# A change to a kernel

A Trainium2 kernel in raw Bass for eight cores. Each change is traced through the code before it is run; then its result is given, and at the end why.

## The reference

~~~python
import math
import jax, jax.numpy as jnp
from jax import lax
import numpy as np
D_MODEL = 1024
BATCH = 4
SEQ = 8192
DEPTH = 1
ATTN_HEADS = 8
HEAD_DIM = 64
ATTN_QK_WIDTH = ATTN_HEADS * 2 * HEAD_DIM
ATTN_V_WIDTH = ATTN_HEADS * 2 * HEAD_DIM
ATTN_WIDTH = ATTN_V_WIDTH
CONV_WIDTH = D_MODEL
CONV_K = 3
N_BRANCHES = 2
NUM_BUCKETS = 32
MAX_DISTANCE = 128
Q_BLOCK = 128
DEEPNORM_ALPHA = (2.0 * DEPTH) ** 0.25
DEEPNORM_BETA = (8.0 * DEPTH) ** -0.25
LN_EPS = 1e-5
RMS_EPS = 1e-5
NEG_INF = -1e30
IN_WIDTHS = [ATTN_QK_WIDTH, ATTN_QK_WIDTH, ATTN_V_WIDTH, ATTN_WIDTH,
             CONV_WIDTH, CONV_WIDTH, CONV_WIDTH, CONV_WIDTH]
IN_SPLITS = [int(s) for s in np.cumsum(IN_WIDTHS)[:-1]]
IN_TOTAL = int(sum(IN_WIDTHS))
kernel_name = "hybrid_diffattn_shortconv_gated_merge"
def layer_norm(x, gain=None, bias=None):
    xf = x.astype(jnp.float32)
    mu = jnp.mean(xf, axis=-1, keepdims=True)
    var = jnp.mean(jnp.square(xf - mu), axis=-1, keepdims=True)
    y = (xf - mu) * lax.rsqrt(var + LN_EPS)
    if gain is not None:
        y = y * gain.astype(jnp.float32) + bias.astype(jnp.float32)
    return y.astype(x.dtype)
def t5_bucket(rel):
    n = jnp.maximum(-rel, 0)
    max_exact = NUM_BUCKETS // 2
    is_small = n < max_exact
    nf = jnp.maximum(n, 1).astype(jnp.float32)
    large = max_exact + (jnp.log(nf / max_exact) / math.log(MAX_DISTANCE / max_exact)
                         * (NUM_BUCKETS - max_exact)).astype(jnp.int32)
    large = jnp.minimum(large, NUM_BUCKETS - 1)
    return jnp.where(is_small, n, large)
def diff_attention(q, k, v, lam, rel_bias):
    b_, s_, _ = q.shape
    nb = s_ // Q_BLOCK
    q = q * (HEAD_DIM ** -0.5)
    q = q.reshape(b_, nb, Q_BLOCK, ATTN_HEADS, 2, HEAD_DIM).transpose(1, 0, 3, 4, 2, 5)
    k = k.reshape(b_, s_, ATTN_HEADS, 2, HEAD_DIM).transpose(0, 2, 3, 1, 4)
    v = v.reshape(b_, s_, ATTN_HEADS, 2 * HEAD_DIM).transpose(0, 2, 1, 3)
    qpos = jnp.arange(s_, dtype=jnp.int32).reshape(nb, Q_BLOCK)
    kpos = jnp.arange(s_, dtype=jnp.int32)
    def block(args):
        q_blk, qp = args
        rel = kpos[None, :] - qp[:, None]
        bias = rel_bias[t5_bucket(rel)].astype(jnp.float32).transpose(2, 0, 1)
        s = jnp.einsum('bhiqd,bhikd->bhiqk', q_blk, k).astype(jnp.float32)
        s = s + bias[None, :, None]
        s = jnp.where((rel <= 0)[None, None, None], s, NEG_INF)
        p = jax.nn.softmax(s, axis=-1)
        a = p[:, :, 0] - lam * p[:, :, 1]
        return jnp.einsum('bhqk,bhkd->bhqd', a.astype(v.dtype), v)
    o = lax.map(block, (q, qpos))
    return o.transpose(1, 0, 3, 2, 4).reshape(b_, s_, ATTN_HEADS, 2 * HEAD_DIM)
def short_conv(bg, cg, xin, conv_w):
    v = cg * xin
    vp = jnp.pad(v, ((0, 0), (CONV_K - 1, 0), (0, 0)))
    s_ = v.shape[1]
    conv = conv_w[0] * vp[:, 0:s_] + conv_w[1] * vp[:, 1:s_ + 1] + conv_w[2] * vp[:, 2:s_ + 2]
    return bg * conv
def hybrid_layer(x, mod, w_in, lq1, lk1, lq2, lk2, subln_gain, rel_bias, conv_w,
                 w_branch, w_gate, b_gate, w_out, ln_gain, ln_bias, lambda_init):
    shift, scale, gate = jnp.split(mod, 3, axis=-1)
    u = layer_norm(x) * (1.0 + scale[:, None]) + shift[:, None]
    proj = jnp.einsum('bsd,de->bse', u, w_in)
    q, k, v, z_a, bg, cg, xin, z_c = jnp.split(proj, IN_SPLITS, axis=-1)
    lam = (jnp.exp(jnp.sum(lq1.astype(jnp.float32) * lk1.astype(jnp.float32)))
           - jnp.exp(jnp.sum(lq2.astype(jnp.float32) * lk2.astype(jnp.float32)))
           + lambda_init)
    o = diff_attention(q, k, v, lam, rel_bias).astype(jnp.float32)
    o = o * lax.rsqrt(jnp.mean(jnp.square(o), axis=-1, keepdims=True) + RMS_EPS)
    o = (o * subln_gain.astype(jnp.float32) * (1.0 - lambda_init)).astype(x.dtype)
    y_attn = o.reshape(x.shape[0], x.shape[1], ATTN_WIDTH) * jax.nn.silu(z_a)
    y_conv = short_conv(bg, cg, xin, conv_w) * jax.nn.silu(z_c)
    g_a, g_c = jnp.split(jax.nn.sigmoid(jnp.einsum('bsd,de->bse', u, w_gate) + b_gate), 2, axis=-1)
    merged = (g_a * jnp.einsum('bse,ed->bsd', y_attn, w_branch[0])
              + g_c * jnp.einsum('bse,ed->bsd', y_conv, w_branch[1]))
    out = jnp.einsum('bsd,de->bse', merged, w_out)
    return layer_norm(DEEPNORM_ALPHA * x + (1.0 + gate[:, None]) * out, ln_gain, ln_bias)
def setup_inputs(seed: int = 0) -> dict:
    key = jax.random.key(seed)
    ks = jax.random.split(key, 24)
    f32 = jnp.float32
    d = D_MODEL
    x = jax.random.normal(ks[0], (BATCH, SEQ, d), f32)
    c = jax.random.normal(ks[1], (BATCH, d), f32)
    w_ada = jax.random.normal(ks[2], (DEPTH, d, 3 * d), f32) * (d ** -0.5) * 0.1
    b_ada = jax.random.normal(ks[3], (DEPTH, 3 * d), f32) * 0.02
    col_scale = [1.0, 1.0, DEEPNORM_BETA, 1.0, 1.0, 1.0, DEEPNORM_BETA, 1.0]
    pieces = [jax.random.normal(kk, (DEPTH, d, wdt), f32) * (d ** -0.5) * sc
              for kk, wdt, sc in zip(jax.random.split(ks[4], len(IN_WIDTHS)), IN_WIDTHS, col_scale)]
    w_in = jnp.concatenate(pieces, axis=-1)
    lambda_q1 = jax.random.normal(ks[5], (DEPTH, HEAD_DIM), f32) * 0.1
    lambda_k1 = jax.random.normal(ks[6], (DEPTH, HEAD_DIM), f32) * 0.1
    lambda_q2 = jax.random.normal(ks[7], (DEPTH, HEAD_DIM), f32) * 0.1
    lambda_k2 = jax.random.normal(ks[8], (DEPTH, HEAD_DIM), f32) * 0.1
    subln_gain = 1.0 + 0.02 * jax.random.normal(ks[9], (DEPTH, 2 * HEAD_DIM), f32)
    rel_bias = jax.random.normal(ks[10], (NUM_BUCKETS, ATTN_HEADS), f32) * 0.3
    conv_w = jax.random.normal(ks[11], (DEPTH, CONV_K, CONV_WIDTH), f32) * (CONV_K ** -0.5)
    w_branch = jax.random.normal(ks[12], (DEPTH, N_BRANCHES, ATTN_WIDTH, d), f32) * (ATTN_WIDTH ** -0.5) * DEEPNORM_BETA
    w_gate = jax.random.normal(ks[13], (DEPTH, d, N_BRANCHES * d), f32) * (d ** -0.5)
    b_gate = jax.random.normal(ks[14], (DEPTH, N_BRANCHES * d), f32) * 0.1
    w_out = jax.random.normal(ks[15], (DEPTH, d, d), f32) * (d ** -0.5) * DEEPNORM_BETA
    ln_gain = 1.0 + 0.02 * jax.random.normal(ks[16], (DEPTH, d), f32)
    ln_bias = 0.02 * jax.random.normal(ks[17], (DEPTH, d), f32)
    return {"x": x, "c": c, "w_ada": w_ada, "b_ada": b_ada, "w_in": w_in,
            "lambda_q1": lambda_q1, "lambda_k1": lambda_k1, "lambda_q2": lambda_q2, "lambda_k2": lambda_k2,
            "subln_gain": subln_gain, "rel_bias": rel_bias, "conv_w": conv_w, "w_branch": w_branch,
            "w_gate": w_gate, "b_gate": b_gate, "w_out": w_out, "ln_gain": ln_gain, "ln_bias": ln_bias}
def reference(x, c, w_ada, b_ada, w_in, lambda_q1, lambda_k1, lambda_q2, lambda_k2,
              subln_gain, rel_bias, conv_w, w_branch, w_gate, b_gate, w_out, ln_gain, ln_bias):
    h = x
    for l in range(DEPTH):
        lambda_init = 0.8 - 0.6 * math.exp(-0.3 * l)
        mod = jnp.einsum('bd,de->be', c, w_ada[l]) + b_ada[l]
        h = hybrid_layer(h, mod, w_in[l], lambda_q1[l], lambda_k1[l], lambda_q2[l], lambda_k2[l],
                         subln_gain[l], rel_bias, conv_w[l], w_branch[l], w_gate[l], b_gate[l],
                         w_out[l], ln_gain[l], ln_bias[l], lambda_init)
    return h
~~~

## The kernel

This version passes the check below. Parts that the changes do not touch are left out, as marked.

~~~python
import math
from contextlib import ExitStack
import numpy as np
import concourse.bass as bass
import concourse.mybir as mybir
from concourse.bass_utils import run_bass_kernel_spmd
F32 = mybir.dt.float32
BF16 = mybir.dt.bfloat16
ALU = mybir.AluOpType
AF = mybir.ActivationFunctionType
AX = mybir.AxisListType
D = 1024
S = 8192
# ... lines 14 to 19 left out
NT = 8
def MM(out, lhsT, rhs, start=True, stop=True):
    return lambda e: e.matmul(out(), lhsT(), rhs(), start=start, stop=stop)
# ... lines 23 to 33 left out
def TT(out, in0, in1, op):
    return lambda e: e.tensor_tensor(out(), in0(), in1(), op)
# ... lines 36 to 39 left out
def STT(out, in0, scalar, in1, op0, op1):
    return lambda e: e.scalar_tensor_tensor(out(), in0(), scalar, in1(), op0, op1)
def CP(out, in_):
    return lambda e: e.tensor_copy(out(), in_())
class Pool:
    def __init__(self, name, units, aps, fifo=True):
        self.name, self.units, self.aps, self.fifo = name, units, aps, fifo
        self.queue, self.ptr = [], 0
class VB:
    __slots__ = ("pool", "slot", "nt", "nd", "ops", "base", "i")
    def __init__(self, pool):
        self.pool, self.slot, self.nt, self.nd = pool, None, 0, 0
        self.ops, self.base = [], []
        self.i = len(pool.queue)
        pool.queue.append(self)
    def ap(self):
        return self.pool.aps[self.slot]
class Op:
    __slots__ = ("engs", "dur", "fns", "dma", "deps", "nwait", "succ", "vbs", "fresh", "prio", "seq", "kind",
                 "pair", "gate", "eng", "start", "end", "idx", "need", "sem", "val", "prev", "lat", "done", "sched",
                 "nbytes", "deps0")
class Graph:
# ... lines 62 to 68 left out
    def op(self, engs, dur, fns, reads=(), writes=(), prio=5, kind="x", nbytes=0, lat=0.0):
# ... lines 70 to 72 left out
        o.fns = fns if isinstance(fns, list) else [fns]
        o.dma = o.engs[0] == "sp"
        o.prio, o.seq, o.kind, o.nbytes, o.lat = prio, len(self.ops), kind, nbytes, lat
        o.pair, o.gate, o.succ, o.sched, o.done = None, 0.0, [], False, False
        o.need, o.sem, o.val, o.prev, o.idx = False, None, None, 0, 0
        deps, seen, fresh, vbs = [], set(), [], []
        wset = list(dict.fromkeys(writes))
        ws = set(wset)
# ... lines 81 to 111 left out
        o.deps, o.fresh, o.vbs = deps, fresh, vbs
# ... lines 113 to 124 left out
    def dma(self, out, in_, reads=(), writes=(), prio=5, nbytes=65536):
        return self.op("sp", 0.43, (lambda e: e.dma_start(out=out(), in_=in_())), reads, writes, prio, "dma", nbytes)
# ... lines 127 to 135 left out
def hpop(h):
    top = h[0]
    last = h.pop()
# ... lines 139 to 152 left out
def simulate(g, nunits=200):
# ... lines 154 to 176 left out
    st = {"fi": 0, "si": 0, "pi": 0, "fil": 0.0, "mode": "x", "dma": 0.0}
# ... lines 178 to 180 left out
        if o.kind in ("F", "S", "PV"):
# ... lines 182 to 212 left out
        for vb, s_ in taken:
# ... lines 214 to 284 left out
    def pick(e, t):
# ... lines 286 to 296 left out
        _, o, a = best
# ... lines 298 to 307 left out
    while fin < total:
# ... lines 309 to 318 left out
        first = True
        while evs and (first or evs[0][0] <= t + 1e-9):
            ev = hpop(evs)
            first = False
# ... lines 323 to 348 left out
def emit(nc, es, order):
# ... lines 350 to 391 left out
    def mk(e):
        def body(eng):
            waited = {}
            for o in by.get(e, ()):
# ... lines 396 to 404 left out
                for k, (sem, val) in w.items():
                    if waited.get(k, 0) < val:
# ... lines 407 to 415 left out
            if e == "sp":
                for i, sem in enumerate(dsems):
# ... lines 418 to 456 left out
def build_nc():
    nc = bass.Bass("TRN2", target_bir_lowering=False, dynamic_dma_scratch_size=1024)
    def din(name, shape, dt=F32):
        return nc.dram_tensor(name, list(shape), dt, kind="ExternalInput").ap()
    x_all = din("x_all", [S, D])
    x_own = din("x_own", [4096, D])
# ... lines 463 to 481 left out
    out = nc.dram_tensor("out", [4096, D], F32, kind="ExternalOutput").ap()
    def scr(name, shape, dt):
        return nc.dram_tensor(name, list(shape), dt, kind="Internal")
    kT_scr = scr("kT_scr", [8, NT, 128, 1024], BF16).ap()
    v_scr = scr("v_scr", [8, NT, 128, 8, 128], BF16).ap()
    q_scr = scr("q_scr", [NT, 8, 128, 512], BF16).ap()
    uT_scr = scr("uT_scr", [NT, 128, 8, 512], BF16).ap()
# ... lines 489 to 495 stand in the diff
        g = Graph()
        def sb(name, shape, dt=F32):
            return es.enter_context(nc.sbuf_tensor(name, list(shape), dt))
        def mkpool(name, n, shape, dt=F32, fifo=True):
            ts = [sb(f"{name}{i}", shape, dt) for i in range(n)]
            return Pool(name, [((name, i),) for i in range(n)], [t[:] for t in ts], fifo)
        PS = [es.enter_context(nc.psum_tensor(f"ps{i}", [128, 1024], F32)) for i in range(4)]
        PSB = [p.bitcast(BF16) for p in PS]
        bank = [PS[b // 2][:, (b % 2) * 512:(b % 2 + 1) * 512] for b in range(8)]
        bankb = [PSB[b // 2][:, (b % 2) * 1024:(b % 2) * 1024 + 512] for b in range(8)]
# ... lines 506 to 519 stand in the diff
        G1h = sb("G1h", [128, D])
        LGT = sb("LGT", [128, 4, 512])
        lg_rep = LGT[:, 0:2].rearrange("p a b -> p (a b)")
        lb_rep = LGT[:, 2:4].rearrange("p a b -> p (a b)")
        lv = sb("lv", [128, 4, 64])
        lsm = sb("lsm", [128, 8])
        neglam = sb("neglam", [128, 1])
        gain04 = sb("gain04", [128, 1])
        hmask = sb("hmask", [128, 128])
        vh = sb("vh", [128, 8, 128])
        convw = sb("convw", [128, 24])
# ... lines 531 to 537 left out
        PX = mkpool("X", 2, [128, D])
        PST = mkpool("ST", 2, [128, 1024])
        PXN = mkpool("XN", 8, [128, D], BF16)
        PSM = mkpool("SM", 6, [128, 16])
        UT = sb("UT", [128, 8, 2, 8, 64], BF16)
        BIG = sb("BIG", [128, 4, 8, 512], BF16)
        PBIG = Pool("BIG", [(("BIG", i, 0), ("BIG", i, 1)) for i in range(4)], [BIG[:, i] for i in range(4)])
        PUT = Pool("UT", [tuple(("UT", i) for i in range(8)), tuple(("BIG", i, o) for i in (2, 3) for o in range(2))],
                   [UT[:], BIG[:, 2:4].rearrange("p a b c -> p (a b c)").rearrange(
                       "p (k o t s) -> p k o t s", k=8, o=2, t=8)])
        PUT1 = Pool("UT", PUT.units[:1], PUT.aps[:1])
# ... lines 549 to 554 stand in the diff
        PVS = mkpool("VS", 3, [128, 512], BF16)
        PBT = sb("PBT", [128, 8, 2, 512], BF16)
        PPB = Pool("PB", [(("PB", i),) for i in range(8)], [PBT[:, i] for i in range(8)])
        QST = sb("QST", [128, 7, 2, 512], BF16)
        PQS = Pool("QS", [(("QS", i),) for i in range(7)], [QST[:, i] for i in range(7)])
        POE = mkpool("OE", 3, [128, 2, 512])
        PTH = mkpool("TH", 4, [128, 512], fifo=False)
        PHS = mkpool("HS", 7, [128, 24])
        PON = mkpool("ON", 2, [128, 512], BF16)
        TAT = sb("TAT", [128, 7, 528])
        PTA = Pool("TA", [(("TA", i),) for i in range(7)], [TAT[:, i] for i in range(7)])
        PX0 = Pool("X0", list(PX.units) + [(("PB", i), ("PB", i + 1)) for i in (0, 2, 4, 6)] +
# ... lines 567 to 591 left out
        def A(t):
            return lambda: t
        SEQ = {}
        def ld(t, src, key, prio=0, nb=65536, after=()):
            g.dma(A(t), A(src), reads=list(after), writes=[(key, 0)], prio=prio, nbytes=nb)
        ld(ccol[:], c_col, "ccol", nb=4096)
        ld(ident_f[:], ident_in, "ident_f")
        g.op("dve", 0.2, CP(A(ident[:]), A(ident_f[:])), [("ident_f", 0)], [("ident", 0)], 0)
        ld(bac[:], b_ada_col, "bac", nb=8192)
        ld(rba[0:32, :], rel_bias, "rba0", nb=1024)
        ld(nrb[:], rb31, "nrb", nb=4096)
        def memset(t, v, key, n=0.2):
            g.op("dve", n, (lambda e: e.memset(t, v)), [], [(key, 0)], 0)
        memset(rba[32:33, :], -30000.0, "rba1")
# ... lines 606 to 614 stand in the diff
            return vb.ap().bitcast(F32)
        def ada():
            rows_ = [pse() for _ in range(4)]
            for k in range(8):
                w = bigvb()
                def wv(n, w=w):
                    return lambda: w.ap().rearrange("p a b -> p (a b)").bitcast(F32)[:, n * 512:(n + 1) * 512]
                g.dma((lambda w=w: w.ap().rearrange("p a b -> p (a b)").bitcast(F32)), A(w_ss[k]), writes=[(w, 0), ("ada", k)],
                      prio=1, nbytes=1 << 20)
                for n in range(4):
                    g.op("pe", 0.9, MM((lambda vb=rows_[n]: bank[vb.ap()][0:1, :]), A(ccol[:, k:k + 1]), wv(n),
                                       start=(k == 0), stop=(k == 7)), [(w, 0), ("ccol", 0)], [(rows_[n], 0)],
                         kind="F")
            cvb = pse()
            for n in (2, 3, 0, 1):
# ... lines 630 to 632 left out
                fns = [MM((lambda b=4 * n + i_: bank[cvb.ap()][:, b:b + 1]),
# ... lines 634 to 639 left out
        def ln_block(src, pr=6, px=None):
            xb, xn, sm = VB(px or PX), VB(PXN), VB(PSM)
# ... lines 642 to 648 left out
            g.op("dve", 0.1, TS(lambda: sm.ap()[:, 14:15], lambda: sm.ap()[:, 13:14], LN_EPS, None, ALU.add),
                 [(sm, 2)], [(sm, 3)], pr)
            g.op("pool", 0.55, TT(lambda: sm.ap()[:, 14:15], lambda: sm.ap()[:, 14:15], A(mhalf[:, 0:1]), ALU.pow),
                 [("mhalf", 0)], [(sm, 3)], pr)
            g.op("dve", 0.81, (lambda e: e.tensor_scalar(xn.ap(), xb.ap(), sm.ap()[:, 12:13], sm.ap()[:, 14:15],
                                                         ALU.subtract, ALU.mult)),
                 [(xb, 0), (sm, 2), (sm, 3)], [(xn, 0)], pr)
            return xn
        def ln_tile(j, ts=range(8)):
            SEQ.setdefault(("xn", j), []).extend(
                [ln_block(x_all[(8 * j + t) * 128:(8 * j + t + 1) * 128, :], 2 if j < 2 else 6, PX0 if j < 2 else PX)
                 for t in ts])
# ... lines 661 to 669 stand in the diff
                if name[0] == "wo":
                    def v2(f):
                        return lambda: f().rearrange("p (k c) -> p k c", k=2)
                    gs = G1h[:, name[1] * 512:(name[1] + 1) * 512]
                    g.op("dve", 1.25, TT(v2(w.ap), v2(s_.ap), A(gs.unsqueeze(1).broadcast_to([128, 2, 512])), ALU.mult),
                         [(s_, 0), ("G1h", name[1])], [(w, 0)], 4)
                else:
                    flex((0.98, 0.70), ACTV(w.ap, s_.ap, AF.Copy), CP(w.ap, s_.ap), [(s_, 0)], [(w, 0)], 4)
# ... lines 678 to 684 stand in the diff
            def f(e):
                return fa(e) if o.eng == "act" else fd(e)
            o.fns = [f]
            return o
        def fevac(dst, src, reads, writes, prio=2, scale=None, durs=(0.6, 0.69)):
            if scale is None:
                flex(durs, ACTV(dst, src, AF.Copy), CP(dst, src), reads, writes, prio)
            else:
                flex(durs, ACTV(dst, src, AF.Copy, scale=scale), TS(dst, src, scale, None, ALU.mult),
                     reads, writes, prio)
        def fgroup(vb, mms, reads):
            step = 2
            for i in range(0, len(mms), step):
                sub = mms[i:i + step]
                rd = []
                for r in reads[i:i + step]:
                    rd += r
                g.op("pe", sum(m[1] for m in sub), [m[0] for m in sub], rd, [(vb, 0)], kind="F")
        def pse():
            return VB(PSE if SEQ.get("wide") else PSF)
        def mm8(lhs, rhs, reads, n=512):
            vb = pse()
            mms, rds = [], []
# ... lines 708 to 713 left out
        def wcol(w):
            return lambda k: (lambda: w.ap()[:, k * 128:(k + 1) * 128])
        def t_groups(j, halves=(0, 1)):
# ... lines 717 to 720 left out
            for hf in halves:
                for k in range(8):
                    vb = pse()
                    fns = [TR((lambda vb=vb, b=b: bankb[vb.ap()][:, b * 128:(b + 1) * 128]),
                              (lambda x=xns[4 * hf + b], k=k: x.ap()[:, k * 128:(k + 1) * 128]), A(ident[:]))
                           for b in range(4)]
                    g.op("pe", 0.24, fns, [(xns[4 * hf + b], 0) for b in range(4)] + [("ident", 0)], [(vb, 0)],
                         kind="F")
                    def o_(k=k, hf=hf):
                        return uT.ap()[:, k, :, hf * 4:(hf + 1) * 4, :].rearrange("p o t s -> p t o s")
                    def i_(vb=vb):
# ... lines 732 to 736 left out
            if 1 in halves:
                g.dma(A(uT_scr[j]), (lambda: uT.ap()[:, :, 0].rearrange("p k t s -> p k (t s)")),
                      reads=[(uT, k, hf) for k in range(8) for hf in range(2)], writes=[("uTs", j)], prio=4,
                      nbytes=1 << 20)
        def k_group(m, js):
            w = wunit(("k", m))
            for j in js:
                uT = SEQ["uT", j]
                ks = VB(PKS0 if j < 2 else PKS)
# ... lines 746 to 752 left out
        def v_group(hc, ws, j, parts=(0, 1, 2, 3)):
# ... lines 754 to 779 left out
        def attention(j):
            slots_all = SEQ.setdefault("slots", [])
            for h in range(8):
                q = VB(PQ)
                g.dma(q.ap, A(q_scr[j, h]), reads=[("q", j, h)], writes=[(q, 0)], prio=1, nbytes=1 << 17)
                pvb = VB(PSV)
                sums = []
                first = [True]
                for c in range(j + 1):
# ... lines 789 to 803 left out
                    for si, pieces in enumerate(slots):
                        last = c == j and si == 4
                        ps, pb = VB(PSS), VB(PPB)
                        fns, dur = [], 0.0
# ... lines 808 to 824 left out
                        for (t, lo, hi, dl, mk_) in pieces:
# ... lines 826 to 829 left out
                            def pa(pb=pb, dl=dl, w_=w_):
# ... lines 831 to 834 left out
                        fns, dur = [], 0.0
# ... lines 836 to 846 left out
                        if c < j:
                            if si % 2 == 1:
                                qa = VB(PQS)
# ... lines 850 to 855 left out
                                elif si == 7:
# ... lines 857 to 859 left out
                                    while len(sums) > 1 and (sums[-1][0] == sums[-2][0] or c == j - 1):
                                        lv_, a_ = sums.pop()
                                        acc_add(sums[-1][1], a_)
                                        sums[-1] = (max(lv_, sums[-1][0]) + 1, sums[-1][1])
                        elif si == 0 and sums:
                            acc_add(pb, sums[0][1])
                        elif si > 0:
                            for (t, lo, hi, dl, mk_) in pieces:
                                n = hi - lo
                                def da(d=pbs[0], lo=lo, hi=hi):
                                    return d.ap()[:, :, lo:hi]
                                def sa(pb=pb, dl=dl, n=n):
                                    return pb.ap()[:, :, dl:dl + n]
# ... lines 873 to 918 stand in the diff
            sq = VB(PTH)
            def hl(i_):
                return lambda: sq.ap().bitcast(BF16)[:, i_ * 512:(i_ + 1) * 512]
            g.op("act", 0.6, ACTV(hl(0), (lambda: oe.ap()[:, 0, :]), AF.Square), [(oe, 0)], [(sq, 0)], 4)
            g.op("dve", 0.69, TT((lambda: oe.ap()[:, 1, :]), (lambda: oe.ap()[:, 0, :]), (lambda: oe.ap()[:, 0, :]),
                                 ALU.mult), [(oe, 0)], [(oe, 1)], 4)
            g.op("dve", 0.69, TT(hl(1), (lambda: oe.ap()[:, 1, :]), hl(0), ALU.subtract), [(oe, 1), (sq, 0)],
                 [(sq, 1)], 4)
            sv = VB(PSF)
            fns = [MM((lambda f=f: bank[sv.ap()][:, f:f + 1]),
                      (lambda f=f, i_=i_: hl(i_)().rearrange("p (q f) -> p q f", f=4)[:, :, f]),
                      A(ones_b[:, 0:1]), start=(i_ == 0), stop=(i_ == 1)) for f in range(4) for i_ in range(2)]
            g.op("pe", 0.5, fns, [(sq, 0), (sq, 1), ("ones_b", 0)], [(sv, 0)], kind="SQ", prio=1)
            g.op("dve", 0.15, STT((lambda: hs.ap()[:, 16:20]), (lambda: bank[sv.ap()][:, 0:4]), 1.0 / 128.0,
# ... lines 933 to 951 stand in the diff
            g.dma(A(o_scr[j][:, h, :]), on.ap, reads=[(on, 0)], writes=[("o", j, h)], prio=3, nbytes=1 << 17)
        def uview(vb, k):
            return lambda: vb.ap()[:, k, :]
        def conv_items(j):
            st = {}
            def begin():
                st["u"] = bigvb()
                SEQ["up", j] = st["u"]
                g.dma((lambda: st["u"].ap()), A(uT_scr[j]), reads=[("uTs", j)], writes=[(st["u"], 0)], prio=2,
                      nbytes=1 << 20)
# ... lines 962 to 968 left out
            def cx(cb):
# ... lines 970 to 972 left out
                cs = VB(PTA)
# ... lines 974 to 982 left out
                if j == 0:
                    uh = SEQ["uh"]
                    vb = VB(PSF)
                    mms, rds = [], []
# ... lines 987 to 1027 left out
            items = []
# ... lines 1029 to 1039 left out
        def merge_items(j):
            st = {}
            def za(m):
# ... lines 1043 to 1056 left out
                oT = st["o"]
# ... lines 1058 to 1072 left out
            def gb(m):
                if m == 0:
                    st["m"] = bigvb()
                tha = gate("ga", m, m)
                thc = gate("gc", 8 + m, m)
                st["th"] = (tha, thc)
            def br(m):
                tha, thc = st["th"]
                branch("pa", st["o"], tha, m)
                branch("pc", SEQ["yc", j], thc, m)
                mT = st["m"]
# ... lines 1084 to 1100 stand in the diff
                    g.op("dve", 0.75, STT(rv, (lambda cs=cs: xo.ap()[:, cs]), ALPHA, bf(vb), ALU.mult, ALU.add),
                         [(xo, 0), (vb, 0)], [(rr, hc)], 2)
                    g.op("dve", 0.665, (lambda e, hc=hc, rv=rv: e.bn_stats(sm.ap()[:, hc * 6:(hc + 1) * 6], rv())),
                         [(rr, hc)], [(sm, hc)], 4)
                g.op("dve", 0.21, (lambda e: e.bn_aggr(sm.ap()[:, 12:14], sm.ap()[:, 0:12])),
                     [(sm, 0), (sm, 1)], [(sm, 2)], 4)
                g.op("dve", 0.1, TS(lambda: sm.ap()[:, 14:15], lambda: sm.ap()[:, 13:14], LN_EPS, None, ALU.add),
                     [(sm, 2)], [(sm, 3)], 4)
                g.op("pool", 0.55, TT(lambda: sm.ap()[:, 14:15], lambda: sm.ap()[:, 14:15], A(mhalf[:, 0:1]), ALU.pow),
                     [("mhalf", 0)], [(sm, 3)], 4)
                g.op("dve", 1.22, (lambda e: e.scalar_tensor_tensor(rr.ap(), rr.ap(), sm.ap()[:, 12:13], lg_rep,
                                                                    ALU.subtract, ALU.mult)),
                     [(sm, 2), (SEQ["lg"], 0)], [(rr, 0), (rr, 1)], 4)
                g.op("dve", 1.22, (lambda e: e.scalar_tensor_tensor(rr.ap(), rr.ap(), sm.ap()[:, 14:15], lb_rep,
                                                                    ALU.mult, ALU.add)),
                     [(sm, 3), (SEQ["lg"], 1)], [(rr, 0), (rr, 1)], 4)
                g.dma(A(out[r0:r0 + 128, :]), rr.ap, reads=[(rr, 0), (rr, 1)], writes=[("out", r0)], prio=3,
                      nbytes=1 << 19)
# ... lines 1119 to 1155 stand in the diff
            if j == NT - 1:
# ... lines 1157 to 1164 stand in the diff
            fts = [VB(POE), VB(POE)]
            def ft_(h):
                return fts[h // 4].ap().rearrange("p a b -> p (a b)").bitcast(BF16).rearrange(
                    "p (h n) -> p h n", h=4)
            g.dma((lambda: aug.ap()[0:33, 0:512]), A(a_aug), writes=[(aug, 0)], prio=1)
            g.op("dve", 0.1, TS(A(nrb[:]), A(nrb[:]), -1.0, None, ALU.mult), [], [("nrb", 0)], 0)
            g.op("dve", 1.2, CP((lambda: rbrep.ap()[0:33].rearrange("p a (h n) -> p (a h) n", h=4)),
                                A(rba[:, :].unsqueeze(2).broadcast_to([33, 8, 128]))),
                 [("rba0", 0), ("rba1", 0)], [(rbrep, 0)], 0)
            for h in range(8):
                vb = pse()
                g.op("pe", 0.9, MM(bf(vb), (lambda h=h: rbrep.ap()[0:33, h // 4, (h % 4) * 128:(h % 4 + 1) * 128]),
# ... lines 1177 to 1182 stand in the diff
                        qd = 2 * o + io
# ... lines 1184 to 1196 stand in the diff
            late = [("modc", 7)]
            ld(lv[:], lamv, "lv", prio=1, after=late)
            ld(gain04[:], gain_col, "gain04", prio=1, nb=512, after=late)
            g.op("dve", 0.1, TS(A(gain04[:]), A(gain04[:]), 0.5 * (1.0 - LAMBDA_INIT), None, ALU.mult), [],
                 [("gain04", 0)], 1)
            g.op("dve", 0.3, TT(A(lv[:, 0, :]), A(lv[:, 0, :]), A(lv[:, 1, :]), ALU.mult), [], [("lv", 0)], 1)
            g.op("dve", 0.3, TT(A(lv[:, 2, :]), A(lv[:, 2, :]), A(lv[:, 3, :]), ALU.mult), [], [("lv", 0)], 1)
# ... lines 1204 to 1217 left out
        def halo_t():
# ... lines 1219 to 1221 left out
            for hf in range(2):
                vb = pse()
                fns = [TR((lambda vb=vb, b=b: bankb[vb.ap()][:, b * 128:(b + 1) * 128]),
# ... lines 1225 to 1232 left out
        def gate_g1():
# ... lines 1234 to 1236 left out
            for hc in range(2):
                vb = pse()
                for kq in range(2):
# ... lines 1240 to 1242 left out
                    for kk in range(4):
                        k = kq * 4 + kk
                        g.op("pe", 0.9, MM(bf(vb), (lambda k=k: cr.ap()[:, k * 128:(k + 1) * 128]),
                                           (lambda w=w, kk=kk: w.ap().rearrange("p a b -> p (a b)").bitcast(F32)[
                                               :, kk * 512:(kk + 1) * 512]),
                                           start=(k == 0), stop=(k == 7)), [(w, 0), (cr, 0)], [(vb, 0)], kind="F")
                cs = slice(hc * 512, (hc + 1) * 512)
                g.op("dve", 0.7, TT(A(G1h[:, cs]), bf(vb), (lambda cs=cs: bg_.ap()[:, cs]), ALU.add),
                     [(vb, 0), (bg_, 0)], [("G1h", hc)], 2)
                g.op("dve", 0.5, TS(A(G1h[:, cs]), A(G1h[:, cs]), 1.0, 0.5, ALU.add, ALU.mult), [], [("G1h", hc)], 4)
        nslots = [8 * (8 * j + 5) for j in range(NT)]
# ... lines 1254 to 1260 stand in the diff
            r = (lo + hi) / 2
            if sum(max(0.0, r * n_ - k_) for n_, k_ in zip(nslots, kvq)) < ab_total:
                lo = r
            else:
# ... lines 1265 to 1271 stand in the diff
        vw = [v_weights(0)]
        ln_tile(0, range(4, 8))
        vw.append(v_weights(1))
        ln_tile(1)
        lam()
        for j in range(2):
            if j == 1:
                SEQ["wide"] = False
            for hf in range(2):
# ... lines 1281 to 1286 stand in the diff
            q_group(m, (0, 1))
        SEQ["st"] = PST
        late_consts()
        ab = []
        for j in range(NT):
            mi = merge_items(j)
            ne = NE * (j == NT - 1)
# ... lines 1294 to 1345 left out
def make_in_maps(inp):
# ... lines 1347 to 1397 left out
    for half in range(2):
        sft = 64 * (2 * half - 1)
        a = np.zeros((33, 512), np.float32)
        for qd, base_n in enumerate((0, 128, sft, 128 + sft)):
# ... lines 1402 to 1409 left out
    for core in range(NCORES):
        b, half = core // 2, core % 2
        xb = x[b].reshape(64, 2, 64, D)
        x_own = np.ascontiguousarray(xb[:, half].reshape(4096, D))
# ... lines 1414 to 1434 left out
def kernel(**inputs):
# ... lines 1436 to 1440 left out
    outp = np.empty((4, S, D), np.float32)
    for core in range(NCORES):
        b, half = core // 2, core % 2
# ... lines 1444 to 1446 left out
~~~

## The check

Each version is built for the chip and then run in the instruction-level simulator with its race detector on. The run must end, and the outputs must be finite and agree with the reference within bounds. A version can fail by a data race, a semaphore race, a deadlock, NaN or inf, wrong values, a read of memory that it has not written, or a refusal by the build. The simulator fills memory that was never written with NaN and refuses most reads of bytes that still belong to an earlier tile.

## Change 1, to the kernel above

~~~diff
--- before.py
+++ after.py
@@ -489,7 +489,6 @@
     o_scr = scr("o_scr", [NT, 128, 8, 512], BF16).ap()
     w_bf = scr("w_bf", [NU, 128, 1024], BF16).ap()
     m_scr = scr("m_scr", [8 * 4 * MSTR], BF16)
-    l_scr = scr("l_scr", [NT, 8, 2, 512], F32).ap()
     rho_scr = scr("rho_scr", [NT, 8, 128, 4], F32)
     s_scr = scr("s_scr", [NT, 8, 128, 4], F32)
     with ExitStack() as es:
@@ -506,14 +505,13 @@
         PSS = Pool("PSS", [(0, 1), (2, 3)], [PS[0][:], PS[1][:]], fifo=True)
         PSV = Pool("PSV", [(4, 5)], [PS[2][:]], fifo=True)
         PSF = Pool("PSF", [(6,), (7,)], [6, 7], fifo=False)
-        PSA = Pool("PSA", [(b,) for b in range(6)], [0, 1, 2, 3, 4, 5], fifo=False)
         PSE = Pool("PSE", [(b,) for b in (6, 7, 4, 5, 0, 1, 2, 3)], [6, 7, 4, 5, 0, 1, 2, 3], fifo=False)
         def bf(vb):
             return lambda: bank[vb.ap()]
         ident_f = sb("ident_f", [128, 128])
         ident = sb("ident", [128, 128], BF16)
         ones_b = sb("ones_b", [128, 1], BF16)
-        onesAB = sb("onesAB", [128, 2, 128], BF16)
+        ones_f = sb("ones_f", [128, 128])
         mhalf = sb("mhalf", [128, 4])
         modc = sb("modc", [128, 16])
         scale1 = sb("scale1", [128, 8])
@@ -549,6 +547,8 @@
         PW = mkpool("W", 11, [128, 1024], BF16)
         PK = mkpool("K", 4, [128, 1024], BF16)
         PV_ = mkpool("V", 4, [128, 8, 128], BF16)
+        PWT = Pool("WT", list(PK.units) + list(PV_.units),
+                   list(PK.aps) + [a.rearrange("p t d -> p (t d)") for a in PV_.aps])
         PQ = mkpool("Q", 3, [128, 512], BF16)
         PKS = mkpool("KS", 3, [128, 8, 2, 64], BF16)
         PQS_ = mkpool("QB", 4, [128, 512], BF16)
@@ -606,9 +606,7 @@
         memset(ones_b[:], 1.0, "ones_b")
         memset(mhalf[:], -0.5, "mhalf")
         memset(one_f[:], 1.0, "one_f")
-        memset(onesAB[:], 0.0, "onesz")
-        g.op("dve", 0.1, (lambda e: e.memset(onesAB[:, 0, 0:64], 1.0)), [("onesz", 0)], [("onesA", 0)], 0)
-        g.op("dve", 0.1, (lambda e: e.memset(onesAB[:, 1, 64:128], 1.0)), [("onesz", 0)], [("onesB", 0)], 0)
+        memset(ones_f[:], 1.0, "ones_f")
         def bigvb():
             return VB(PBIG)
         def f32view(vb):
@@ -661,9 +659,9 @@
         uses = {}
         def wunit(name):
             u = UID[name]
-            w = VB(PW)
+            w = VB(PWT if SEQ.get("tail") else PW)
             uses[u] = n = uses.get(u, 0) + 1
-            first = 2 if name[0] in ("k", "v", "q") else 1
+            first = 2 if name[0] == "v" else 1
             if n <= first:
                 s_ = VB(SEQ.get("st", PST))
                 g.dma(s_.ap, A(wpk[u]), reads=[SEQ.get("after", ("ada", 5))], writes=[(s_, 0)], prio=2, nbytes=1 << 19)
@@ -678,7 +676,7 @@
                 if n == first:
                     g.dma(A(w_bf[u]), w.ap, reads=[(w, 0)], writes=[("wbf", u)], prio=4, nbytes=1 << 18)
             else:
-                g.dma(w.ap, A(w_bf[u]), reads=[("wbf", u)], writes=[(w, 0)], prio=2, nbytes=1 << 18)
+                g.dma(w.ap, A(w_bf[u]), reads=[("wbf", u)] + ([("attn", 0)] if SEQ.get("tail") else []), writes=[(w, 0)], prio=2, nbytes=1 << 18)
             return w
         def flex(durs, fa, fd, reads, writes, prio):
             o = g.op(("act", "dve"), durs, None, reads, writes, prio)
@@ -873,46 +871,50 @@
                                 g.op("dve", 0.16 + n / 960.0, TT(da, da, sa, ALU.add), [(pb, 0)], [(pbs[0], 0)], 3)
                     if c == j:
                         sums = [pbs[0]]
-                lvb, le = VB(PSF), VB(PTH)
-                nsum = len(sums)
-                for i, qa in enumerate(sums):
-                    fns = [MM(bf(lvb), A(onesAB[:, mp, :]), (lambda qa=qa, mp=mp: qa.ap()[:, mp, :]),
-                              start=(i == 0 and mp == 0), stop=(i == nsum - 1 and mp == 1)) for mp in range(2)]
-                    rd = [(qa, 0), ("onesA", 0), ("onesB", 0)]
-                    if i == 0:
-                        rd += [(x, 0) for x in sums[1:]]
-                    g.op("pe", 0.431, fns, rd, [(lvb, 0), (le, 1)] if i == 0 else [(lvb, 0)], kind="L", prio=1)
-                head_norm(j, h, pvb, lvb, le)
+                lvb, qa = VB(PSF), sums[0]
+                fns = [MM((lambda i_=i_: bank[lvb.ap()][:, i_:i_ + 1]),
+                          (lambda i_=i_: qa.ap()[:, i_ // 4, :].rearrange("p (q f) -> p q f", f=4)[:, :, i_ % 4]),
+                          A(ones_b[:, 0:1])) for i_ in range(8)]
+                g.op("pe", 0.5, fns, [(qa, 0), ("ones_b", 0)], [(lvb, 0)], kind="L", prio=1)
+                head_norm(j, h, pvb, lvb)
         def pair_add(dst, a, b):
             g.op("dve", 0.69, TT(dst.ap, a.ap, b.ap, ALU.add), [(a, 0), (b, 0)], [(dst, 0)], 3)
         def acc_add(dst, a):
             g.op("dve", 0.69, TT(dst.ap, dst.ap, a.ap, ALU.add), [(a, 0)], [(dst, 0)], 3)
-        def head_norm(j, h, pvb, lvb, le):
+        def spread(hs, c0, key):
+            dg, vb = VB(PTH), VB(PSF)
+            g.op("dve", 0.69, TT((lambda: dg.ap().rearrange("k (p f) -> k p f", f=4)),
+                                 A(ident_f[:].unsqueeze(2).broadcast_to([128, 128, 4])),
+                                 (lambda: hs.ap()[:, c0:c0 + 4].unsqueeze(1).broadcast_to([128, 128, 4])), ALU.mult),
+                 [(hs, key), ("ident_f", 0)], [(dg, 0)], 0)
+            g.op("pe", 0.95, MM(bf(vb), A(ones_f[:]), dg.ap), [(dg, 0), ("ones_f", 0)], [(vb, 0)], kind="BC", prio=0)
+            return vb, bf(vb)
+        def head_norm(j, h, pvb, lvb):
+            end = j == NT - 1 and h == 7
             oe, hs = VB(POE0 if j < 2 else POE), VB(PHS)
             for mp in range(2):
                 fevac((lambda mp=mp: oe.ap()[:, mp, :]), (lambda mp=mp: pvb.ap()[:, mp * 512:(mp + 1) * 512]),
                       [(pvb, 0)], [(oe, mp)], prio=1)
-            fevac((lambda: le.ap()[0:65, :]), (lambda: bank[lvb.ap()][0:65, :]), [(lvb, 0)], [(le, 0)], prio=1)
+            g.op("dve", 0.15, CP((lambda: hs.ap()[:, 0:8]), (lambda: bank[lvb.ap()][:, 0:8])), [(lvb, 0)], [(hs, 0)], 1)
             key = (j, h)
-            g.dma(A(l_scr[j, h]), (lambda: le.ap()[0:65:64, :]), reads=[(le, 0)], writes=[("l",) + key], prio=0,
-                  nbytes=4096)
-            g.dma((lambda: hs.ap()[:, 0:8].rearrange("p (m f) -> p m f", m=2)),
-                  A(l_scr[j, h].rearrange("m (p f) -> p m f", f=4)), reads=[("l",) + key], writes=[(hs, 0)], prio=0,
-                  nbytes=4096)
             g.op("dve", 0.2, (lambda e: e.reciprocal(hs.ap()[:, 8:12], hs.ap()[:, 4:8])), [(hs, 0)], [(hs, 1)], 4)
             g.op("dve", 0.15, (lambda e: e.scalar_tensor_tensor(hs.ap()[:, 8:12], hs.ap()[:, 0:4], neglam[:, 0:1],
                                                                hs.ap()[:, 8:12], ALU.mult, ALU.mult)),
                  [(hs, 0), ("neglam", 0)], [(hs, 1)], 4)
-            g.dma(A(rho_scr.ap()[j, h]), (lambda: hs.ap()[:, 8:12]), reads=[(hs, 1)], writes=[("rho",) + key], prio=0,
-                  nbytes=4096)
-            rb = VB(PTH)
             off = (j * 8 + h) * 512
-            g.dma(rb.ap, A(bass.AP(rho_scr, off, [[0, 128], [1, 512]])), reads=[("rho",) + key], writes=[(rb, 0)],
-                  prio=0, nbytes=1 << 18)
+            if end:
+                rb, rba_ = spread(hs, 8, 1)
+            else:
+                g.dma(A(rho_scr.ap()[j, h]), (lambda: hs.ap()[:, 8:12]), reads=[(hs, 1)], writes=[("rho",) + key],
+                      prio=0, nbytes=4096)
+                rb = VB(PTH)
+                rba_ = rb.ap
+                g.dma(rb.ap, A(bass.AP(rho_scr, off, [[0, 128], [1, 512]])), reads=[("rho",) + key],
+                      writes=[(rb, 0)], prio=0, nbytes=1 << 18)
             g.op("dve", 0.15, (lambda e: e.scalar_tensor_tensor(hs.ap()[:, 12:16], hs.ap()[:, 0:4], RMS_EPS,
                                                                hs.ap()[:, 0:4], ALU.mult, ALU.mult)),
                  [(hs, 0)], [(hs, 2)], 4)
-            g.op("dve", 0.69, TT((lambda: oe.ap()[:, 1, :]), (lambda: oe.ap()[:, 1, :]), rb.ap, ALU.mult),
+            g.op("dve", 0.69, TT((lambda: oe.ap()[:, 1, :]), (lambda: oe.ap()[:, 1, :]), rba_, ALU.mult),
                  [(rb, 0)], [(oe, 1)], 4)
             g.op("dve", 0.69, TT((lambda: oe.ap()[:, 0, :]), (lambda: oe.ap()[:, 0, :]), (lambda: oe.ap()[:, 1, :]),
                                  ALU.add), [(oe, 1)], [(oe, 0)], 4)
@@ -933,19 +935,20 @@
                                   (lambda: hs.ap()[:, 12:16]), ALU.mult, ALU.add), [(hs, 2), (sv, 0)], [(hs, 3)], 1)
             g.op("pool", 1.0, TT((lambda: hs.ap()[:, 20:24]), (lambda: hs.ap()[:, 16:20]), A(mhalf[:]), ALU.pow),
                  [(hs, 3), ("mhalf", 0)], [(hs, 4)], 4)
+            if end:
+                sbv, sba = spread(hs, 20, 4)
+                def last():
+                    ot = SEQ["oT", j]
+                    g.op("dve", 0.75, STT((lambda: ot.ap()[:, h, :]), (lambda: oe.ap()[:, 0, :]), gain04[:, 0:1],
+                                          sba, ALU.mult, ALU.mult),
+                         [(oe, 0), (sbv, 0), ("gain04", 0)], [(ot, h)], 0)
+                SEQ["last"] = last
+                return
             g.dma(A(s_scr.ap()[j, h]), (lambda: hs.ap()[:, 20:24]), reads=[(hs, 4)], writes=[("s",) + key], prio=0,
                   nbytes=4096)
             sbv = VB(PTH)
             g.dma(sbv.ap, A(bass.AP(s_scr, off, [[0, 128], [1, 512]])), reads=[("s",) + key], writes=[(sbv, 0)],
                   prio=0, nbytes=1 << 18)
-            if j == NT - 1 and h == 7:
-                def last():
-                    ot = SEQ["oT", j]
-                    g.op("dve", 0.75, STT((lambda: ot.ap()[:, h, :]), (lambda: oe.ap()[:, 0, :]), gain04[:, 0:1],
-                                          sbv.ap, ALU.mult, ALU.mult),
-                         [(oe, 0), (sbv, 0), ("gain04", 0)], [(ot, h)], 4)
-                SEQ["last"] = last
-                return
             on = VB(PON)
             g.op("dve", 0.75, STT(on.ap, (lambda: oe.ap()[:, 0, :]), gain04[:, 0:1], sbv.ap, ALU.mult, ALU.mult),
                  [(oe, 0), (sbv, 0), ("gain04", 0)], [(on, 0)], 4)
@@ -1084,17 +1087,19 @@
                 g.op("dve", 0.7, TT((lambda: mT.ap()[:, m, :]), (lambda: tha.ap()[:, 0:512]),
                                     (lambda: thc.ap()[:, 0:512]), ALU.add), [(tha, 0), (thc, 0)], [(mT, m)], 4)
             def outp(a):
+                tail = j == NT - 1
+                SEQ["tail"] = tail
                 if a == 0:
                     st["wo"] = [[wunit(("wo", hc, q)) for q in range(4)] for hc in range(2)]
                 mT = st["m"]
-                xo, rr, sm = VB(PST), VB(PX), VB(PSM)
+                xo, rr, sm = VB(PX0 if tail else PST), VB(PX0 if tail else PX), VB(PSM)
                 r0 = j * 512 + a * 128
-                g.dma(xo.ap, A(x_own[r0:r0 + 128, :]), writes=[(xo, 0)], prio=2, nbytes=1 << 19)
+                g.dma(xo.ap, A(x_own[r0:r0 + 128, :]), reads=[("attn", 0)] if tail else [], writes=[(xo, 0)], prio=2, nbytes=1 << 19)
                 for hc in range(2):
                     ws = st["wo"][hc]
                     vb = mm8((lambda k: (lambda: mT.ap()[:, k, a * 128:(a + 1) * 128])),
                              (lambda k, ws=ws: (lambda: ws[k // 2].ap()[:, (k % 2) * 512:(k % 2 + 1) * 512])),
-                             lambda k: [(ws[k // 2], 0), (mT, k)])
+                             lambda k: [(ws[k // 2], 0), (mT, k, a // 2) if tail else (mT, k)])
                     cs = slice(hc * 512, (hc + 1) * 512)
                     def rv(cs=cs):
                         return rr.ap()[:, cs]
@@ -1119,37 +1124,30 @@
             def early(m):
                 st["th", m] = (gate("ga", m, m), gate("gc", 8 + m, m))
                 branch("pc", SEQ["yc", j], st["th", m][1], m)
-            def late():
-                st["m"] = bigvb()
-                mT = st["m"]
-                ws = [wunit(("pa", m)) for m in range(8)]
-                vbs = [VB(PSA) for _ in range(6)] + [VB(PSF) for _ in range(2)]
-                ot = st["o"]
-                def mm(m, k):
-                    return MM(bf(vbs[m]), wcol(ws[m])(k), uview(ot, k), start=(k == 0), stop=(k == 7))
-                def early_k(m):
-                    for ks in ((0, 1), (2, 3), (4, 5), (6,)):
-                        g.op("pe", 0.2155 * len(ks), [mm(m, k) for k in ks],
-                             [(ws[m], 0), ("attn", 0)] + [(ot, k) for k in ks], [(vbs[m], 0)], kind="F")
-                for m in range(6):
-                    early_k(m)
+            def half(hf):
+                if hf == 0:
+                    st["m"] = bigvb()
+                    st["pa"] = [wunit(("pa", m)) for m in range(8)]
+                mT, ot = st["m"], st["o"]
+                cs = slice(256 * hf, 256 * hf + 256)
                 for m in range(8):
-                    if m >= 6:
-                        early_k(m)
-                    g.op("pe", 0.2155, mm(m, 7), [(ws[m], 0), (ot, 7)], [(vbs[m], 0)], kind="F")
+                    w = st["pa"][m]
+                    vb = pse()
+                    mms = [(MM((lambda vb=vb: bank[vb.ap()][:, 0:256]), wcol(w)(k),
+                               (lambda k=k: ot.ap()[:, k, cs]), start=(k == 0), stop=(k == 7)), 0.11) for k in range(8)]
+                    fgroup(vb, mms, [[(w, 0), (ot, k), ("attn", 0)] for k in range(8)])
                     tha, thc = st["th", m]
-                    g.op("dve", 0.75, STT((lambda tha=tha: tha.ap()[:, 0:512]), (lambda tha=tha: tha.ap()[:, 0:512]),
-                                          1.0, bf(vbs[m]), ALU.add, ALU.mult), [(vbs[m], 0)], [(tha, 0)], 2)
-                    g.op("dve", 0.7, TT((lambda m=m: mT.ap()[:, m, :]), (lambda tha=tha: tha.ap()[:, 0:512]),
-                                        (lambda thc=thc: thc.ap()[:, 0:512]), ALU.add), [(tha, 0), (thc, 0)],
-                         [(mT, m)], 4)
+                    g.op("dve", 0.45, STT((lambda tha=tha: tha.ap()[:, cs]), (lambda tha=tha: tha.ap()[:, cs]),
+                                          1.0, (lambda vb=vb: bank[vb.ap()][:, 0:256]), ALU.add, ALU.mult),
+                         [(vb, 0)], [(tha, 0)], 2)
+                    g.op("dve", 0.43, TT((lambda m=m: mT.ap()[:, m, cs]), (lambda tha=tha: tha.ap()[:, cs]),
+                                         (lambda thc=thc: thc.ap()[:, cs]), ALU.add), [(tha, 0), (thc, 0)],
+                         [(mT, m, hf)], 2)
             items = []
             if j == NT - 1:
                 items += [(5.25, lambda m=m: early(m)) for m in range(8)]
             for m in range(8):
                 items.append((1.75, lambda m=m: za(m)))
-            if j == NT - 1:
-                items.append((14.0, late))
             for m in range(8 if j < NT - 1 else 0):
                 items.append((3.5, lambda m=m: gb(m)))
                 items.append((3.5, lambda m=m: br(m)))
@@ -1157,8 +1155,13 @@
                 def widen():
                     SEQ["wide"] = True
                 items.append((0.0, widen))
-            for a in range(4):
-                items.append((3.5, lambda a=a: outp(a)))
+                for hf in range(2):
+                    items.append((7.0, lambda hf=hf: half(hf)))
+                    for a in (2 * hf, 2 * hf + 1):
+                        items.append((3.5, lambda a=a: outp(a)))
+            else:
+                for a in range(4):
+                    items.append((3.5, lambda a=a: outp(a)))
             return items
         def masks():
             aug, rbrep = VB(PTH), VB(POE)
@@ -1177,6 +1180,8 @@
                                    (lambda: aug.ap()[0:33, 0:512])), [(rbrep, 0), (aug, 0)], [(vb, 0)], kind="F")
                 g.op("act", 0.69, ACTV((lambda h=h: ft_(h)[:, h % 4, :]), bf(vb), AF.Exp, bias=nrb[:, h:h + 1]),
                      [(vb, 0), ("nrb", 0)], [(fts[h // 4], h)], 1)
+            return fts, ft_
+        def masks2(fts, ft_):
             for o in range(2):
                 for io in range(2):
                     for hg in range(2):
@@ -1184,13 +1189,14 @@
                         g.dma(A(bass.AP(m_scr, (16 * hg + qd) * MSTR, [[129, 64], [4 * MSTR, 4], [1, 127]])),
                               (lambda o=o, qd=qd, hg=hg: ft_(4 * hg)[o * 64:(o + 1) * 64, :,
                                                                      qd * 128:qd * 128 + 127]),
-                              reads=[(fts[hg], 4 * hg + h) for h in range(4)], writes=[("m", qd, hg)], prio=1)
+                              reads=[(fts[hg], 4 * hg + h) for h in range(4)] + [("uTs", 0)], writes=[("m", qd, hg)],
+                              prio=5)
             for o in range(2):
                 for io in range(2):
                     qd = 2 * o + io
                     g.dma(A(M[o * 64:(o + 1) * 64, :, io * 64:(io + 1) * 64]),
                           A(bass.AP(m_scr, qd * MSTR + 63, [[128, 64], [4 * MSTR, 8], [1, 64]])),
-                          reads=[("m", qd, 0), ("m", qd, 1)], writes=[("Mq", qd)], prio=1)
+                          reads=[("m", qd, 0), ("m", qd, 1)], writes=[("Mq", qd)], prio=3)
             g.op("dve", 0.1, (lambda e: e.tensor_copy(lsm[:, 6:7], M[:, 0, 0:1])), [("Mq", q_) for q_ in range(4)],
                  [("M", 0), ("lsm6", 0)], 0)
         def lam():
@@ -1254,7 +1260,7 @@
         kvq = [(16 * 0.24 + 40 * 1.724) if 1 < j < NT - 1 else 0.0 for j in range(NT)]
         nslots[0] = nslots[1] = 0
         nslots[2], nslots[3] = 0.8 * nslots[2], 0.8 * nslots[3]
-        NE = 2
+        NE = 7
         ab_total = NT * 80 * 1.75 - (24 + 3 * (8 - NE)) * 1.75
         lo, hi = 0.0, 3.0
         for _ in range(50):
@@ -1265,7 +1271,7 @@
                 hi = r
         budget = [max(0.0, r * n_ - k_) for n_, k_ in zip(nslots, kvq)]
         SEQ["wide"] = True
-        masks()
+        fts, ft_ = masks()
         ada()
         SEQ["st"] = PST0
         ln_tile(0, range(4))
@@ -1281,6 +1287,8 @@
                 t_groups(j, (hf,))
                 for hc in range(2):
                     v_group(hc, vw[hc], j, (2 * hf, 2 * hf + 1))
+            if j == 0:
+                masks2(fts, ft_)
         g0 = g.filtime
         for m in range(8):
             k_group(m, (0, 1))
~~~

### Trace

1. Hunks in order.
- `l_scr` (DRAM) goes, and so does pool `PSA` (banks 0 to 5).
- `onesAB` [128,2,128] bf16 is replaced by `ones_f` [128,128] fp32, with its memsets.
- A new pool `PWT` lies over the eight K and V slots.
- `wunit`: tail pool, `first` for k and q goes 2 to 1, and an `("attn", 0)` read is added in the tail.
- The row sums become eight one-column matmuls into one PSF bank.
- New `spread` (PTH tile plus PSF bank). `head_norm` drops the `le` DMA trip and, for j=7, h=7, the rho and s trips.
- `outp`: tail pools, and `mT` keys by half.
- `late` becomes `half(0)`, `half(1)`; `widen` moves ahead of them.
- `masks` splits into `masks` and `masks2`.
- `NE` goes 2 to 7.

2. Space. `onesAB` took 2·128·2 = 512 bytes a partition; `ones_f` takes 128·4 = 512. `PWT` and `spread` add no tile. SBUF total is unchanged.

3. Is one `sums` entry enough? In tile j, chunks c<j push (level, vb) tuples, and `while len(sums) > 1 and (... or c == j - 1)` folds them to one at si=7. At c=j, si=0 runs `acc_add(pb, sums[0][1])`, later slots add into `pbs[0]`, and `sums = [pbs[0]]` closes. For j=0 there is no earlier chunk and the last assignment still holds. So `sums[0]` is a VB and nothing is lost.

4. Sum layout. Matmul `i_` takes map `i_ // 4` and positions 4q+f with f=`i_ % 4`: a [128,128] bf16 stationary operand, against `ones_b` [128,1]. Column `i_` of partition q is the sum for map m, position 4q+f. The old load `"m (p f) -> p m f"` gave hs[p, 4m+f] the same number. First trip i_=0: map 0, f=0. Middle i_=5: map 1, f=1. Last i_=7: map 1, f=3.

5. Do eight `start=True` matmuls in one bank destroy each other? The Trainium skill's PSUM page says `first_mm` clears the bits of the bank, not the data. Each column is a group of one matmul, so no later accumulation meets a cleared bit. The copy `hs.ap()[:, 0:8]` reads exactly the eight written columns on all 128 partitions, ordered by `(lvb, 0)`.

6. `spread`. `dg[k, 4p+f] = ident_f[k,p] * hs[k, c0+f]`, shape [128,128,4] in 512 fp32 columns. `ones_f.T @ dg` gives every partition hs[p, c0+f] at column 4p+f: the order in which the DRAM trip wrote and broadcast it. N=512 fp32 fills one bank. Call c0=8 reads key 1, written by the reciprocal and the STT; call c0=20 reads key 4, written by the pool pow. `ident_f` is loaded by `ld`, `ones_f` by `memset(..., "ones_f")`, both under key 0. dg is fully written before the PE reads it.

7. Operands of the users. The rb multiply has `oe` in SBUF and `rba_` in PSUM; `last` has `oe` in SBUF, `gain04` as scalar and `sba` in PSUM. Each has one PSUM tensor input on VectorE, which the skill's PSUM page allows.

8. Could the PSF banks lock up? PSF has banks 6 and 7. In the last head lvb is released after its copy, rb after the multiply, sv after its STT, and sbv stays until `last`. sbv then holds one bank, and the z_a groups (`pse()` before `widen`) have the other. `last` needs the `oT` tile, `oe` and sbv, none of which needs a second PSF bank. The place where `SEQ["last"]` is called is left out; the old `late` needed (ot, 7) just as `half` does. How `simulate` treats the new kind "BC" is also left out; the printed test names only "F", "S" and "PV", and "L" and "SQ" already lie outside it.

9. `wunit` with `first` = 1 for k and q. Use 1 loads fp32, casts and stores `w_bf[u]`, writing `("wbf", u)`; use 2 reads `w_bf[u]` under that key. The read follows the store. For "v" the old path stands.

10. Tail weights. `half(0)` runs with `SEQ["tail"]` False, since the last earlier `outp` (j=6) set it so: its eight `pa` units come from PW, which has 11. `outp(0)` of j=7 sets it True and takes eight `wo` units from PWT, which has 4+4. `half(1)` asks for no weight. Is there a wait on attention's reads of K and V? The DMA reads `("attn", 0)`, and units carry the K and V names. Views: [128,8,128] as "p (t d)" is 1024 columns, the shape of a W slot. By j=7 these units are past their first use, so the `w_bf` branch is taken.

11. `half`. For hf=0 columns 0:256, for hf=1 columns 256:512. Each m has eight matmuls, k=0 starting and k=7 stopping, into columns 0:256 of one bank, in pairs by `fgroup` with tuples (fn, 0.11) as `m[0]`, `m[1]`. The STT updates `tha[:, cs]` only, so half 1 finds its columns still raw. `mT[:, m, cs]` is written under `(mT, m, hf)`. `outp(a)` reads columns a·128 on under `(mT, k, a // 2)`: a=0,1 meet half 0, a=2,3 meet half 1, and items run half 0, outp 0, 1, half 1, outp 2, 3. Each read has its writer.

12. Banks in the tail. `widen` lets `pse()` use PSE, banks 0 to 7, among them attention's 0 to 5. Does anything hold back a write on PSS or PSV? Each group of `half` reads `("attn", 0)`, and PSE shares unit numbers with PSS, PSV and PSF, as the opening phase with `wide` True also does. The writer of `("attn", 0)` is left out, but the removed `late` read that name as well.

13. `outp` tail pools. xo and rr now come from PX0: two PX units, four PB pairs (2·2·512·2 = 4096 bytes, a [128,1024] fp32 tile) and a left-out rest. xo's DMA reads `("attn", 0)`; rr is first written by the STT, which follows a matmul behind attention. The order xo0, rr0, xo1 has no cycle: STT 0 does not need xo1. What the remaining PX0 units overlap cannot be told.

14. `masks2`. fts are two of the three POE tiles, and rbrep the third, freed after its matmuls. The DMAs now also read `("uTs", 0)`, written in `t_groups(0, (1,))`, which is recorded before `masks2`. M is filled under `("Mq", qd)` and then marked `("M", 0)` before any recorded attention. No printed code needs POE between; the left-out PX0 rest might, but layer-norm tiles also have PX and PB slots.

15. `NE = 7` moves five more `early` items than `NE = 2` did, so 10 more gate tiles live longer. The pool of `gate` is left out. The old list ran all eight `early` before `late`, so 16 were already live together; the capacity exists, though whether all of it is free during attention is not shown. `ab_total` counts 3·(8−NE), matching 5.25/1.75 = 3, and the two halves give 7+7 = 14, as `late` did.

16. Weighing. No printed line breaks a value, an order or an operand rule. The remaining exposure is slot deadlock in unseen pools (gate tiles under `NE = 7`, PX0's rest) and a leftover use of a removed name. The riskiest new access is the `wo` load into K and V slots, closed by the K and V unit names that `PWT` carries. The forecast is a pass.

Verdict before the run: it passes the check (chance of passing: 80 in 100).

### Result

The version produced NaN or inf.

~~~text
NonfiniteError: PBT has 66 nan elements, 0.40283203125%
~~~

## Trying a fix

The message counts 66 NaN in PBT; 66 over 0.40283203125% is 16384, one 128 by 128 view, the size of each new row-sum operand. `fns` is called only in `emit`, after recording. Its lambdas bind `i_` but leave `lvb` and `qa` to the locals of `attention`, reassigned for every head. So heads 0 to 6 read head 7's slot and write head 7's bank, while reads, writes and slots were planned for their own. In tile 0 that slot likely still holds fp32 from `PX0`; read as bf16, low halves give NaN about once in 256, 64 of 16384. The removed lines bound `qa=qa` and took the bank through `bf(lvb)`. A repair must freeze both at recording. The printed lambdas of `spread`, `head_norm` and `half` bind theirs or use locals fixed per call.

~~~diff
--- before.py
+++ after.py
@@ -873,6 +873,6 @@
                         sums = [pbs[0]]
                 lvb, qa = VB(PSF), sums[0]
-                fns = [MM((lambda i_=i_: bank[lvb.ap()][:, i_:i_ + 1]),
-                          (lambda i_=i_: qa.ap()[:, i_ // 4, :].rearrange("p (q f) -> p q f", f=4)[:, :, i_ % 4]),
+                fns = [MM((lambda i_=i_, lvb=lvb: bank[lvb.ap()][:, i_:i_ + 1]),
+                          (lambda i_=i_, qa=qa: qa.ap()[:, i_ // 4, :].rearrange("p (q f) -> p q f", f=4)[:, :, i_ % 4]),
                           A(ones_b[:, 0:1])) for i_ in range(8)]
                 g.op("pe", 0.5, fns, [(qa, 0), ("ones_b", 0)], [(lvb, 0)], kind="L", prio=1)
~~~

Each head now reads the sum tile and writes the bank that its own operation declares, so the waits and slots cover the real accesses. The patch adds no tile, operation or dependency, and the space total and the planned order stay as they were. The build had already completed, which speaks against a slot deadlock. What remains is a second fault hidden behind this one, in the tail with `PX0`, `PWT` and the halves, where several lines are left out. Chance of passing: 85 in 100.

The patched version passed the check.

The run confirms that binding `lvb` and `qa` for each head cures the fault, with no order or overlap given up and all of the change kept; the patched version was not run on a chip. It does not show which head or slot gave the NaN: that tile 0's slot held fp32 data from `PX0` stays likely, since most of that pool is left out. The printed code shows no other place to mend.

## Why change 1 failed

The rule is Python's and visible in the code: a lambda looks up a free name when it is called. `VB.ap()` returns `self.pool.aps[self.slot]`, and `slot` starts as `None`, so the call has to wait for the slots. Before the change, `qa=qa` and `bf(lvb)` protected these lines.

A chip would be harmed: heads 0 to 6 sum head 7's slot, and fill the bank their own copy reads only where it happens to be head 7's, since PSF has two banks (not run).

The trace in hindsight. Step 4 checked the index arithmetic of `qa.ap()[:, i_ // 4, :]` but assumed that `qa` meant the current head's, so its match with the old load's numbers is false for heads 0 to 6. Step 5 then claimed that "`hs.ap()[:, 0:8]` reads exactly the eight written columns". That does not follow for heads 0 to 6: the copy uses the `lvb` passed to `head_norm`, the matmuls the last head's, and the two are the same bank only by chance.

Step 16 therefore ranked the wrong risk, and its "No printed line breaks a value, an order or an operand rule" is false. Steps 3 and 6 hold. The exposures feared in steps 8, 13 and 15 did not stop the patched version, which keeps those lines and passed.

To carry over. When a change rewrites deferred lambdas inside a loop, list every free name in each and check that any name the loop rebinds is bound by a default argument or by a call; dependency lists evaluated at once do not prove which tile the instruction will address.
